# A change to a kernel

A Trainium2 kernel in Tile. Each change is traced through the code before it is run; then its result is given, and at the end why.

## The inputs

From the reference program:

~~~python
D_MODEL = 1024
BATCH = 1
SEQ = 128
DEPTH = 2
DEC_BATCH = 1
DEC_SEQ = 512
PAST_LEN = 128
GRID_W = 64
D_MIX = 1024
Q_BLK = 128
ROPE_BASE = 10000.0
NORM_EPS = 1e-6
NEG_INF = -1e30
F32 = jnp.float32
W_A = 256
H_A = 4
N_A = 64
LORA_W = 64
LORA_A = 64
GN_EPS = 64e-5
W_B = 256
H_B = 4
KV_B = 2
G_B = 2
HD_B = 64
WINDOW = 128
W_C = 256
NB_C = 4
BS_C = 64
CONV_W = 4
C_RG = 8.0
W_D = 256
H_D = 4
DQ_D = 32
HD_D = 64
PROJ_SIZES = (W_A, W_A, W_A, LORA_W, LORA_A, W_A,
              H_B * HD_B, KV_B * HD_B, KV_B * HD_B, W_B,
              W_C, W_C,
              H_D * 2 * DQ_D, H_D * 2 * DQ_D, H_D * HD_D, W_D)
P_TOTAL = 3456
kernel_name = 'hybrid_diffusion_prefix_step'
~~~

The reference program's inputs, by name, type and shape:

~~~text
x_prompt: float32 [1, 128, 1024]
x_sample: float32 [1, 512, 1024]
c: float32 [1, 1024]
cache_win_k: float32 [1, 2, 128, 2, 64]
cache_win_v: float32 [1, 2, 128, 2, 64]
cache_diff_k: float32 [1, 2, 128, 4, 2, 32]
cache_diff_v: float32 [1, 2, 128, 4, 64]
state_rwkv: float32 [1, 2, 2, 4, 64, 64]
state_lru: float32 [1, 2, 2, 256]
c_ctx: float32 [1024]
w_mod: float32 [2, 1024, 3072]
b_mod: float32 [2, 3072]
g_pre: float32 [2, 1024]
g_post: float32 [2, 1024]
w_in: float32 [2, 1024, 3456]
w_out: float32 [2, 1024, 1024]
rwkv_w0: float32 [2, 2, 256]
rwkv_w_up: float32 [2, 2, 64, 256]
rwkv_a0: float32 [2, 2, 256]
rwkv_a_up: float32 [2, 2, 64, 256]
rwkv_k_k: float32 [2, 256]
rwkv_k_a: float32 [2, 256]
rwkv_r_k: float32 [2, 4, 64]
rwkv_gn_g: float32 [2, 256]
rwkv_gn_b: float32 [2, 256]
win_sink: float32 [2, 4]
lru_conv_w: float32 [2, 4, 256]
lru_conv_b: float32 [2, 256]
lru_wa: float32 [2, 2, 4, 64, 64]
lru_ba: float32 [2, 2, 256]
lru_wx: float32 [2, 2, 4, 64, 64]
lru_bx: float32 [2, 2, 256]
lru_lambda: float32 [2, 2, 256]
diff_lambda: float32 [2, 4, 32]
diff_subln_g: float32 [2, 64]
~~~

## The kernel

This version passes the check below. Parts that the changes do not touch are left out, as marked.

~~~python
import itertools
import math
from contextlib import ExitStack, contextmanager
import numpy as np
import concourse.bass as bass
import concourse.tile as tile
from concourse import mybir
F32 = mybir.dt.float32
F32R = mybir.dt.float32r
I32 = mybir.dt.int32
AF = mybir.ActivationFunctionType
ALU = mybir.AluOpType
AX = mybir.AxisListType
PSUM = bass.MemoryType.PSUM
L = 2
D = 1024
T = 640
NT = 5
KC = 8
NCH = 10
EPS = 1e-6
C_ID = 0
C_AT = 128
C_WM = C_AT + 256
C_IND = C_WM + 256
C_SEL = C_IND + 2
C_C64 = C_SEL + 2
C_S64 = C_C64 + 256
C_C32 = C_S64 + 256
C_S32 = C_C32 + 128
C_EYE = C_S32 + 128
NCONST = C_EYE + 64
_o = 0
PCOL = {}
for _n, _w in [("gpre", 8), ("gpost", 8), ("bmod", 24), ("kk", 2), ("ka", 2), ("w0", 4), ("a0", 4), ("rk", 2),
               ("cw", 8), ("cb", 2), ("ba", 4), ("bx", 4), ("lam", 4), ("h0", 4), ("sub", 1),
               ("dl", 128), ("sink", 4)]:
    PCOL[_n] = _o
    _o += _w
NPAR = _o
DECAY = math.exp(-0.5)
U = 1280
SLOTS = {"HA": 4, "HB": 4, "WP": 3.2, "WQ": 3.2, "ZA": 4, "K": 4, "KPP": 0.2, "F": 14.2}
N_RAW = 2
RAW = 1024
f = lambda *us: tuple(("F", u) for u in us)
M_H = (("HA", 0), ("HB", 0))
M_WC = ((("WP", 0), ("WP", 1.6)), (("WQ", 0), ("WQ", 1.6)))
M_WF = ((("WP", 0), ("WP", 0.8)), (("WP", 1.6), ("WP", 2.4)))
M_SV, M_T1 = ("F", 0), f(13.2, 13.4, 13.6)
M_KF, M_RF, M_KK, M_WA = ("K", 0), ("K", 1), ("K", 2), ("K", 3)
M_TMO = 8
M_DQ = f(10, 11, 9)
M_ST = f(*(10 + 0.2 * k for k in range(10)))
M_LORA, M_SEG = ("F", 13.8), ("K", 3.5)
M_PT = (("ZA", 0), ("ZA", 0.5), ("ZA", 1), ("ZA", 1.5), ("ZA", 2), ("ZA", 2.5))
M_KR = (f(2, 3), f(4, 5))
M_AT = ("ZA", 0)
M_BKT = (f(4, 5), (("K", 0), ("K", 1)))
M_BK = (f(10, 11), f(6, 7))
M_KT = (("F", 6), ("K", 2))
M_X, M_IT, M_Z = (("F", 7), ("WQ", 2)), ((("KPP", 0), ("F", 7.8)), (("KPP", 0), ("WQ", 2.8))), (("F", 7), ("WQ", 2))
M_N = M_NT = f(12, 6)
M_NS, M_Y = (("WQ", 0), ("WQ", 2)), ("WQ", 1)
M_S, M_FIN = (("K", 2), ("K", 0)), ("K", 0.8)
M_SQ, M_GN, M_BON = ("WQ", 2), ("K", 2.4), ("WQ", 0)
M_MIX = (("K", 3), None, ("F", 12), ("F", 7))
M_EW = f(10, 10.4, 10.8, 11.2)
M_PK, M_CK, M_CKH, M_KPP = ("F", 13.2), ("WQ", 3), ("F", 13.95), ("KPP", 0)
M_QP, M_KP = (("ZA", 0), ("ZA", 2)), (("ZA", 1), ("ZA", 3))
M_E = (("K", 1), ("K", 1.5), ("F", 6), ("F", 6.5))
M_DSQ = ("F", 13.2)
M_CX, M_CV, M_LT, M_LH, M_LW = ("F", 2), ("F", 3.02), f(4.04, 4.54, 5.04) + (("K", 0),), ("K", 0.5), ("K", 2)
M_MS = ((("WQ", 0), ("WQ", 1)), (("HA", 0), ("HA", 1)), (("HA", 2), ("HA", 3)), (("HB", 0), ("HB", 1)))
M_WA_ = [("WP", 0), ("WP", 0.8), ("WP", 1.6), ("WP", 2.4), ("HB", 2), ("HB", 2.8)]
M_WB = [("ZA", 0), ("ZA", 0.8), ("ZA", 1.6), ("ZA", 2.4)]
M_YO = f(2, 2.8, 3.6, 4.4, 5.2)
M_GP = f(10, 11)
M_PX, M_HF = f(12, 12.8), f(8, 8.4, 9, 9.4)
M_X0, M_XN0, M_HF0, M_S80 = f(8, 8.8, 9.6, 10.4, 11.2), f(0, 0.8, 1.6, 2.4, 3.2), f(13, 13.4), f(12.8, 13.8)
M_MW0 = [("ZA", 0.8 * k) for k in range(5)] + [("K", 0.8 * k) for k in range(5)] + [("F", 4 + 0.8 * k) for k in range(5)]
del f
HP = 2000
E_BANKS = (6, 1), (2,), (7,)
CUT = 22
GATE = {0: (1, 0), 1: (1, 1), 2: (3, 0), 3: (3, 1), 6: (2, 0), 7: (2, 1), 13: (0, 0), 14: (0, 1)}
def _consts():
    c = np.zeros((128, NCONST), np.float32)
    c[:, C_ID:C_ID + 128] = np.eye(128, dtype=np.float32)
    s = (np.arange(128) % 64)[:, None]
    t = np.arange(64)[None]
    c[:, C_AT:C_AT + 256] = np.concatenate([s < t, s <= t, s > t, s >= t], 1)
    p = np.arange(128)
    c[:, C_WM:C_WM + 128] = np.where(p[None] >= p[:, None], 0.0, -1e30)
    c[:, C_WM + 128:C_WM + 256] = np.where(p[None] <= p[:, None], 0.0, -1e30)
    c[:, C_EYE:C_EYE + 64] = np.concatenate([np.eye(64), np.eye(64)], 0)
    c[:, C_IND] = p < 64
    c[:, C_IND + 1] = p >= 64
    for r in range(2):
        c[r::32, C_SEL + r] = 1.0
    tok = np.arange(512)
    pos = [(tok // 64).astype(np.float32), (tok % 64).astype(np.float32)]
    for dim, co, so in ((64, C_C64, C_S64), (32, C_C32, C_S32)):
        q = dim // 4
        inv = (np.float32(10000.0) ** (-np.arange(0, dim // 2, 2, dtype=np.float32) / np.float32(dim // 2))).astype(np.float32)
        cs, sn = [], []
        for ps in pos:
            ang = ps[:, None] * inv[None]
            cs += [np.cos(ang), np.cos(ang)]
            sn += [-np.sin(ang), np.sin(ang)]
        cs = np.concatenate(cs, 1).astype(np.float32)
        sn = np.concatenate(sn, 1).astype(np.float32)
        for i in range(4):
            c[:, co + i * dim:co + (i + 1) * dim] = cs[i * 128:(i + 1) * 128]
            c[:, so + i * dim:so + (i + 1) * dim] = sn[i * 128:(i + 1) * 128]
    return c
def _perm_gk(n0):
    i = np.arange(256).reshape(2, 2, 64)
    return n0 + i.transpose(1, 0, 2).reshape(-1)
TMC = 6
FMT = 15
def _col_order():
    r = np.arange
    ar, ak, av, wa, ag, bq, bk, bg, cx, cg, dq, dk, dv, dg = (
        0, 256, 512, 768, 896, 1152, 1408, 1664, 1920, 2176, 2432, 2688, 2944, 3200)
    tm = np.concatenate([r(bk, bk + 256), _perm_gk(bq), r(dk, dk + 256), r(dv, dv + 256), r(dq, dq + 256), r(av, av + 256)])
    fm = np.concatenate([_perm_gk(bg), r(dg, dg + 256), r(cx, cx + 256), r(cg, cg + 256),
                         r(ak, ak + 256), r(wa, wa + 128), r(ar, ar + 256), r(ag, ag + 256)])
    return tm, fm
def prepare(inp):
    f = lambda n: np.asarray(inp[n], np.float32)
    o = {}
    o["consts"] = _consts()
    o["x0"] = np.concatenate([f("x_sample")[0], f("x_prompt")[0]], 0)
    cc = np.stack([f("c")[0], f("c_ctx")], -1)
    o["cvec"] = np.ascontiguousarray(cc.reshape(KC, 128, 2).transpose(1, 0, 2))
    tm, fm = _col_order()
    w = f("w_in")
    def chunks(w, n):
        a = w.reshape(L, KC, 128, -1, n)
        return np.ascontiguousarray(a.transpose(0, 3, 2, 1, 4))
    o["w_tm"] = chunks(w[:, :, tm], 256)
    o["w_fm"] = chunks(w[:, :, fm], 128)
    rows = np.concatenate([np.arange(256), _perm_gk(256), np.arange(512, 1024)])
    o["w_o"] = chunks(f("w_out")[:, rows], 256)
    k = np.arange(D).reshape(KC, 1, 128)
    cols = np.concatenate([np.concatenate([k, D + k], 1).reshape(-1), 2 * D + np.arange(D)])
    o["w_m"] = chunks(f("w_mod")[:, :, cols], 256)
    par = np.zeros((L, 128, NPAR), np.float32)
    def put(n, a):
        par[:, :, PCOL[n]:PCOL[n] + a.shape[2]] = a
    fmv = lambda a: a.reshape(L, -1, 128).transpose(0, 2, 1)
    put("gpre", fmv(f("g_pre")))
    put("bmod", fmv(f("b_mod")))
    put("gpost", fmv(f("g_post")))
    put("kk", fmv(f("rwkv_k_k")))
    put("ka", fmv(f("rwkv_k_a")))
    put("w0", fmv(f("rwkv_w0").reshape(L, 512)))
    put("a0", fmv(f("rwkv_a0").reshape(L, 512)))
    put("rk", fmv(f("rwkv_r_k").reshape(L, 256)))
    put("cw", fmv(f("lru_conv_w").reshape(L, 1024)))
    put("cb", fmv(f("lru_conv_b")))
    put("ba", fmv(f("lru_ba").reshape(L, 512)))
    put("bx", fmv(f("lru_bx").reshape(L, 512)))
    put("lam", fmv(f("lru_lambda").reshape(L, 512)))
    put("h0", fmv(f("state_lru")[0].reshape(L, 512)))
    put("sub", np.tile(f("diff_subln_g"), (1, 2))[:, :, None])
    put("dl", np.broadcast_to(f("diff_lambda").reshape(L, 1, 128), (L, 128, 128)))
    sk = f("win_sink").reshape(L, 2, 2).transpose(0, 2, 1).reshape(L, 1, 4)
    put("sink", np.broadcast_to(sk, (L, 128, 4)))
    o["par"] = par
    o["rows"] = np.concatenate([f("rwkv_gn_g"), f("rwkv_gn_b")], 1)
    o["lora"] = np.ascontiguousarray(np.concatenate([f("rwkv_w_up"), f("rwkv_a_up")], 2).transpose(0, 2, 1, 3))
    lw = np.stack([f("lru_wa"), f("lru_wx")], 2)
    lw = lw.reshape(L, 2, 2, 2, 2, 64, 64).transpose(0, 4, 5, 1, 2, 3, 6)
    o["lruw"] = np.ascontiguousarray(lw.reshape(L, 128, 8, 64))
    st = f("state_rwkv")[0].reshape(L, 2, 2, 2, 64, 64)
    o["s0"] = np.ascontiguousarray(st.transpose(0, 3, 5, 1, 2, 4).reshape(L, 128, 4, 64))
    o["cwk"] = np.ascontiguousarray(f("cache_win_k")[0].reshape(L, 128, 128).transpose(0, 2, 1))
    o["cwv"] = np.ascontiguousarray(f("cache_win_v")[0].reshape(L, 128, 128))
    dk = f("cache_diff_k")[0].reshape(L, 128, 8, 32).transpose(0, 3, 2, 1)
    o["cdk"] = np.ascontiguousarray(np.concatenate([dk, dk, dk], 1))
    o["cdv"] = np.ascontiguousarray(f("cache_diff_v")[0].reshape(L, 128, 256))
    return o
OUTS = {"y": (T, D), "nwk": (L, 128, 128), "nwv": (L, 128, 128), "ndk": (L, 128, 256), "ndv": (L, 128, 256),
        "nsr": (L, 128, 4, 64), "nsl": (L, 128, 4)}
def finish(r):
    y = r["y"]
    sr = r["nsr"].reshape(L, 2, 64, 2, 2, 64).transpose(0, 3, 4, 1, 5, 2).reshape(1, L, 2, 4, 64, 64)
    sl = r["nsl"].reshape(L, 128, 2, 2).transpose(0, 2, 3, 1).reshape(1, L, 2, 256)
    c = np.ascontiguousarray
    return (c(y[512:])[None], c(y[:512])[None],
            r["nwk"].reshape(1, L, 128, 2, 64), r["nwv"].reshape(1, L, 128, 2, 64),
            r["ndk"].reshape(1, L, 128, 4, 2, 32), r["ndv"].reshape(1, L, 128, 4, 64), c(sr), c(sl))
class Net:
    def __init__(self, tc, es, I, O, dbg=None):
        self.tc, self.nc, self.I, self.O = tc, tc.nc, I, O
        self.dbg = dbg or {}
        nc = tc.nc
        self.V, self.A, self.G, self.P = nc.vector, nc.scalar, nc.gpsimd, nc.tensor
        self.pool = es.enter_context(tc.tile_pool(name="sb", bufs=1))
        self.ps = es.enter_context(tc.tile_pool(name="ps", bufs=1, space=PSUM))
        self.dram = es.enter_context(tc.tile_pool(name="dr", bufs=1, space=bass.MemoryType.DRAM))
        self.slots = {}
        self.banks = self.ps.tile([128, 8, 512], F32, name="banks")
        self.n = 0
        self.rot = {}
        self.sm_tag = "sm"
        self.t_banks = (4, 5)
    def sb(self, shape, tag, bufs=1, dt=F32):
        self.n += 1
        return self.pool.tile(list(shape), dt, tag=tag, bufs=bufs, name=f"{tag}_{self.n}")
    def new(self, *slots, dt=F32):
        for k in slots:
            self.n += 1
            self.slots[k] = dt, self.pool.tile([128, round(SLOTS[k] * U)], dt, tag=k, bufs=1, name=f"{k}_{self.n}")
    def at(self, place, shape, dt=F32):
        has, tile = self.slots[place[0]]
        o, n = round(place[1] * U), math.prod(shape[1:])
        assert o + n <= round(SLOTS[place[0]] * U), (place, shape)
        v = tile[0:shape[0], o:o + n]
        if dt != has:
            v = v.bitcast(dt)
        if len(shape) > 2:
            ax = "abcdef"[:len(shape) - 1]
            v = v.rearrange(f"p ({' '.join(ax)}) -> p {' '.join(ax)}", **dict(zip(ax, shape[1:])))
        return v
    def turn(self, key, places):
        k = self.rot.get(key, 0)
        self.rot[key] = k + 1
        return places[k % len(places)]
    def sm(self, shape, dt=F32):
        return self.sb(shape, self.sm_tag, 16 if self.sm_tag == "sm" else 12, dt)
    def psv(self, v, shape):
        v = v[0:shape[0], 0:math.prod(shape[1:])]
        if len(shape) > 2:
            ax = "abcdef"[:len(shape) - 1]
            v = v.rearrange(f"p ({' '.join(ax)}) -> p {' '.join(ax)}", **dict(zip(ax, shape[1:])))
        return v
    def bank(self, b, shape):
        return self.psv(self.banks[:, b, :], shape)
    def pair(self, b, shape=None):
        v = self.banks[:, b:b + 2, :]
        return v if shape is None else self.psv(v.rearrange("p a b -> p (a b)"), shape)
    def pg(self, shape):
        return self.bank(self.turn("g", (0, 1)), shape)
    def pt(self, shape):
        return self.bank(self.turn("t", self.t_banks), shape)
    def pr(self, shape):
        return self.bank(self.turn("r", self.r_banks), shape)
    def prp(self):
        return self.pair(self.turn("rp", self.r_pairs))
    def pp(self):
        return self.pair(self.turn("p", (4, 6)))
    def mm(self, out, lhsT, rhs, start=True, stop=True):
        self.P.matmul(out, lhsT, rhs, start=start, stop=stop)
    def dump(self, name, ap):
        if name in self.dbg:
            self.nc.sync.dma_start(self.dbg[name], ap)
    def rsqrt(self, out, x, scale, eps):
        V = self.V
        n = x.shape[-1]
        v, w, y = (self.sm([128, n]) for _ in range(3))
        V.tensor_scalar(v, x, scale, eps, op0=ALU.mult, op1=ALU.add)
        V.tensor_scalar(y.bitcast(I32), v.bitcast(I32), -0.5, float(0x5F3759DF), op0=ALU.mult, op1=ALU.add)
        V.tensor_scalar(w, v, -0.5, None, op0=ALU.mult)
        for it in range(3):
            q = self.sm([128, n])
            if n == 1:
                V.scalar_tensor_tensor(q, y, y, w, op0=ALU.mult, op1=ALU.mult)
            else:
                V.tensor_tensor(q, y, y, op=ALU.mult)
                V.tensor_tensor(q, q, w, op=ALU.mult)
# ... lines 274 to 277 left out
    def setup(self):
        nc, I = self.nc, self.I
        cv = self.sb([128, KC, 2], "cv")
        nc.sync.dma_start(cv, I["cvec"])
        self.c = self.sb([128, NCONST], "const")
        nc.sync.dma_start(self.c, I["consts"])
        self.ident = self.c[:, C_ID:C_ID + 128]
        self.cs = self.sb([128, KC, 32], "cs")
        self.G.memset(self.cs, 0.0)
        th = self.sb([128, KC, 2], "th")
        self.A.activation(th, cv, AF.Tanh, scale=0.5)
        h = self.sb([128, KC, 2], "th2")
        self.V.scalar_tensor_tensor(h, th, 1.0, cv, op0=ALU.add, op1=ALU.mult)
        self.V.tensor_scalar(self.cs[:, :, 0:2], h, 0.5, None, op0=ALU.mult)
        self.xd = self.dram.tile([T, D], F32, name="xd")
    def params(self, l):
        nc, I = self.nc, self.I
        p = self.sb([128, NPAR], "par", 2)
        nc.sync.dma_start(p, I["par"][l])
        return lambda n, j=0, w=1: p[:, PCOL[n] + j:PCOL[n] + j + w]
    def layer_weights(self, l):
        nc, I = self.nc, self.I
        self.lora = self.at(M_LORA, [128, 2, 256])
        nc.sync.dma_start(self.lora, I["lora"][l])
# ... lines 302 to 314 left out
    def mod_columns(self, s):
        ps = self.pg([128, 2, 2])
        for j in range(2):
            self.mm(ps[:, j, :], s[:, 128 * j:128 * j + 128], self.c[:, C_SEL:C_SEL + 2])
        return ps
    def modulation(self, l, par, start=False):
        V = self.V
        gmul, gadd = self.mod[l]
        for k in range(KC):
            self.mark("modulation")
            ps = self.mod_columns(self.mod_chunk(l, k, start))
            V.tensor_scalar(gadd[:, k, :], ps[:, 0, :], par("bmod", k), None, op0=ALU.add)
            t = self.sb([128, 2], "smm", 2)
            V.tensor_scalar(t, ps[:, 1, :], par("bmod", 8 + k), 1.0, op0=ALU.add, op1=ALU.add)
            V.tensor_scalar(gmul[:, k, :], t, par("gpre", k), None, op0=ALU.mult)
            yield
    def gates(self, l, par):
        gg = self.gg
        for i in range(4):
            self.mark("modulation")
            ps = self.mod_columns(self.mod_chunk(l, KC + i, False))
            for j in range(2):
                k = 2 * i + j
                self.V.tensor_scalar(gg[:, k, :], ps[:, j, :], par("bmod", 16 + k), par("gpost", k), op0=ALU.add, op1=ALU.mult)
            yield
    def mod_tiles(self, l):
        self.mod[l] = self.sb([128, KC, 2], "gmul", 2), self.sb([128, KC, 2], "gadd", 2)
    def gate_rows(self):
        self.gp = [self.at(u, [128, 1024]) for u in M_GP]
        for st in range(2):
            for q in range(2):
                ps = self.pg([128, 512])
                for k in range(4):
                    self.mm(ps[:, 128 * k:128 * k + 128], self.gg[:, 4 * q + k, st:st + 1].to_broadcast([128, 128]), self.ident)
                self.A.activation(self.gp[st][:, 512 * q:512 * q + 512], ps, AF.Copy)
    def norm(self, x, xn):
        ss = self.sm([128, 1])
        self.A.activation(xn, x, AF.Square, accum_out=ss)
        r = self.sm([128, 1])
        self.rsqrt(r, ss, 1.0 / D, EPS)
        self.V.tensor_scalar(xn, x, r, None, op0=ALU.mult)
    def modulate(self, i, xn, mod, places):
# ... lines 357 to 359 left out
        for q in range(2):
# ... lines 361 to 364 left out
            for k in range(4):
                kk = 4 * q + k
                self.A.activation(h[:, k, :], ps[:, k, :], AF.Identity,
                                  bias=gadd[:, kk, st:st + 1], scale=gmul[:, kk, st:st + 1])
            self.split(self.hhi[:, 4 * q:4 * q + 4, tk], self.hlo[:, 4 * q:4 * q + 4, tk], h)
    def split(self, hi, lo, x, eng=None):
        if eng == "act":
            self.A.activation(hi, x, AF.Copy)
        else:
            self.G.tensor_scalar(hi, x, 1.0, 0.0, op0=ALU.mult, op1=ALU.add)
        self.V.tensor_tensor(lo, x, hi.bitcast(F32), op=ALU.subtract)
    def raw(self):
        self.n += 1
        return self.pool.tile([128, RAW], F32, tag="raw", bufs=N_RAW, name=f"raw_{self.n}")
    def weight(self, pieces, hi, lo):
        for src, sel in pieces:
            k, n = src.shape[1:]
            w = self.raw()[:, 0:k * n].rearrange("p (k n) -> p k n", n=n)
            self.nc.sync.dma_start(w, src)
            self.split(sel(hi), sel(lo), w, "act")
        return hi, lo
    def w256(self, src):
        places = self.turn("wc", M_WC)
        if self.slots["WQ"][0] != F32R:
            places = M_WC[0]
        if isinstance(src, list):
            n = 128 * len(src)
            pieces = [(a, lambda t, j=j: t[:, :, 128 * j:128 * j + 128]) for j, a in enumerate(src)]
        else:
            n = 256
            pieces = [(src[:, 4 * j:4 * j + 4, :], lambda t, j=j: t[:, 4 * j:4 * j + 4, :]) for j in range(2)]
        return self.weight(pieces, *(self.at(u, [128, KC, n], F32R) for u in places))
    def w128(self, src):
        return self.weight([(src, lambda t: t)], *(self.at(u, [128, KC, 128], F32R) for u in self.turn("wf", M_WF)))
    def gemm_tm(self, ps, ahi, alo, w):
        hi, lo = w
        n = len(ahi)
        for k in range(n):
            self.mm(ps, ahi[k], hi[k], start=k == 0, stop=False)
            self.mm(ps, ahi[k], lo[k], start=False, stop=False)
            self.mm(ps, alo[k], hi[k], start=False, stop=k == n - 1)
    def gemm_fm(self, ps, w, j, half):
        hi, lo = w
        s = slice(320 * half, 320 * half + 320)
        c = slice(128 * j, 128 * j + 128)
        for k in range(KC):
            self.mm(ps, hi[:, k, c], self.hhi[:, k, s], start=k == 0, stop=False)
            self.mm(ps, hi[:, k, c], self.hlo[:, k, s], start=False, stop=False)
            self.mm(ps, lo[:, k, c], self.hhi[:, k, s], start=False, stop=k == KC - 1)
    def t1(self, shape):
        return self.at(self.turn("t1", M_T1), shape)
    def rope(self, E, dst, x, i, nh, dim, co, so):
        c = self.c
        cs = c[:, co + i * dim:co + (i + 1) * dim].unsqueeze(1).to_broadcast([128, nh, dim])
        sn = c[:, so + i * dim:so + (i + 1) * dim].rearrange("p (g t s) -> p g t s", g=2, t=2)
        t1 = dst.rearrange("p (h d) -> p h d", d=dim)
        t2 = self.t1([128, 2, nh, 2, dim // 4])
        E.tensor_tensor(t1, x.rearrange("p (h d) -> p h d", d=dim), cs, op=ALU.mult)
        xs = x.rearrange("p (h g t s) -> p t h g s", g=2, t=2, s=dim // 4)
        ds = dst.rearrange("p (h g t s) -> p t h g s", g=2, t=2, s=dim // 4)
        for t in range(2):
            E.tensor_tensor(t2[:, t], xs[:, 1 - t], sn[:, :, t, :].unsqueeze(1).to_broadcast([128, nh, 2, dim // 4]), op=ALU.mult)
            E.tensor_tensor(ds[:, t], ds[:, t], t2[:, t], op=ALU.add)
    def tm_alloc(self, l):
        I, nc = self.I, self.nc
# ... lines 430 to 434 left out
        self.qkv = self.dram.tile([3, 128, NT, 256], F32, tag="qkv", bufs=2, name=f"qkv_{self.n}")
        self.SV = self.at(M_SV, [128, NT, 2, 4, 64])
        ctx = self.sb([128, 2, 128], "ctx")
# ... lines 438 to 440 left out
    def tm_chunk(self, l, ch):
        w = [[t[:, k, :] for k in range(KC)] for t in self.w256(self.I["w_tm"][l, ch])]
        later = None
        for i in (4, 0, 1, 2, 3):
            self.mark("tm_chunk")
            tk = slice(i * 128, i * 128 + 128)
            ps = self.pg([128, 256])
            self.gemm_tm(ps, [self.hhi[:, k, tk] for k in range(KC)], [self.hlo[:, k, tk] for k in range(KC)], w)
            if later:
                later()
# ... lines 451 to 465 left out
            def rest():
                pt = self.pt([128, 128])
                self.P.transpose(pt, r, self.ident)
                A.activation(self.kT[:, i * 128:i * 128 + 128], pt, AF.Copy)
# ... lines 470 to 476 left out
            def rest():
                pt = self.pt([128, 2, 128])
                for g in range(2):
                    self.P.transpose(pt[:, g, :], r[:, 128 * g:128 * g + 128], self.ident)
                A.activation(self.qT[:, :, tk], pt, AF.Copy)
# ... lines 482 to 503 left out
    def fm(self, l, ts, w):
        for j, t in enumerate(ts):
            for half in range(2):
                ps = self.pg([128, 320])
                self.gemm_fm(ps, w, j, half)
                self.fm_evac(l, t, half, ps)
    def fm_evac(self, l, t, half, ps):
        A, V = self.A, self.V
# ... lines 512 to 526 left out
        elif t in (4, 5):
            if t == 4 and half == 0:
                self.cx = self.at(M_CX, [128, 2, 646])
                self.G.memset(self.cx, 0.0)
            m = t - 4
# ... lines 532 to 549 left out
    def window_probs(self, i, g):
        V, A = self.V, self.A
# ... lines 552 to 581 left out
    def window_values(self, i, g, n, lo, hi, e, s, es):
        V, A, P = self.V, self.A, self.P
# ... lines 584 to 618 left out
    def diff_lam(self, l, lam_init):
        V, A = self.V, self.A
        pr = self.at(M_CKH, [128, 2, 32])
        dl = self.par("dl", 0, 128).rearrange("p (a b c) -> p a b c", a=2, b=2)
        V.tensor_tensor(pr, dl[:, :, 0, :], dl[:, :, 1, :], op=ALU.mult)
        sm = self.sm([128, 2])
        V.reduce_sum(sm, pr, axis=AX.X)
        A.activation(sm, sm, AF.Exp)
        d = self.sm([128, 1])
        V.tensor_tensor(d, sm[:, 0:1], sm[:, 1:2], op=ALU.subtract)
        self.nlam = self.sb([128, 1], "nlam")
        V.tensor_scalar(self.nlam, d, -1.0, -lam_init, op0=ALU.mult, op1=ALU.add)
    def diff_pack(self, l, h):
        A, V, G, P = self.A, self.V, self.G, self.P
# ... lines 633 to 656 left out
        raw = self.at(M_CK, [96, 2, 128])
# ... lines 658 to 663 left out
    def diff_probs(self, h, i, qp, kp, kpp):
        V, A = self.V, self.A
# ... lines 666 to 669 left out
        sums = self.sm([128, 2])
        e = [self.at(self.turn("e", M_E), [128, 2, 320]) for m in range(2)]
        for m in range(2):
            ps = self.pair(4 + 2 * m)
# ... lines 674 to 680 left out
    def diff_values(self, h, i, e, sums):
        V, A, P = self.V, self.A, self.P
# ... lines 683 to 704 left out
    def diff(self, l, lam_init):
        V, G, P = self.V, self.G, self.P
        self.mark("diff")
        self.diff_lam(l, lam_init)
        self.dqt, self.dkt, self.dv = (self.at(u, [128, NT, 256]) for u in M_DQ)
        for j, t in enumerate((self.dqt, self.dkt, self.dv)):
            self.nc.sync.dma_start(t, self.qkv[j])
        self.dr0 = self.sb([128, 2, 2 * NT], "dr0")
        self.dvc = self.sb([128, 256], "ctx")
        self.nc.sync.dma_start(self.dvc, self.I["cdv"][l])
        self.dy = self.dqt
        last = None
        packs = self.diff_pack(l, 0)
        for h in range(4):
            for i in (4, 0, 1, 2, 3):
                self.mark("diff")
                u = self.diff_probs(h, i, *packs)
                if last:
                    self.diff_values(*last)
                last = u
                if h == 2 and i == 0:
                    self.diff_out(0, lam_init)
                if i == 2 and h < 3:
                    nxt = self.diff_pack(l, h + 1)
                yield
            packs = nxt
        self.mark("diff")
        self.diff_values(*last)
        self.diff_out(1, lam_init)
    def diff_out(self, m, lam_init):
        V, G, P = self.V, self.G, self.P
# ... lines 736 to 753 left out
    def lru(self, l):
        V, A, G = self.V, self.A, self.G
        self.mark("lru")
        cx = self.cx
        lruw = self.at(M_LW, [128, 8, 64])
        self.nc.sync.dma_start(lruw, self.I["lruw"][l])
        y = self.at(M_CV, [128, 2, 646])
        for m in range(2):
            V.tensor_scalar(y[:, m, 2:645], cx[:, m, 2:645], self.par("cw", 4 + m), self.par("cb", m),
# ... lines 763 to 782 left out
        sp4 = self.sb([128, 4], "sp4")
        V.tensor_scalar(sp4, sp2, 4.0, None, op0=ALU.mult)
        hb = self.sb([128, 8], "hb")
# ... lines 786 to 788 left out
        for m in range(2):
            h0 = self.at(M_LH, [128, T])
            for d in range(2):
                j = 2 * d + m
                t0_, t1_, a, q = (self.at(u, [128, T]) for u in M_LT)
                th = [t0_, t1_]
                for gate in range(2):
# ... lines 796 to 831 left out
    def rwkv_norm(self):
        V, A, G, P = self.V, self.A, self.G, self.P
# ... lines 834 to 867 left out
    def rwkv_pre(self, d):
        V, A, G = self.V, self.A, self.G
# ... lines 870 to 880 left out
        for m in range(2):
# ... lines 882 to 902 left out
            KR = self.KR[d, m] = self.at(M_KR[d][m], [128, NCH, 2, 64])
# ... lines 904 to 910 left out
            BK = self.bk[d, m] = self.at(M_BK[d][m], [128, NT, 4, 64])
# ... lines 912 to 920 left out
    def rwkv_mats(self, d):
        V = self.V
        AT = self.AT[d] = self.at(M_AT, [128, 2, NT, 4, 128])
# ... lines 924 to 935 left out
    def rwkv_ends(self, d):
        A, G, P = self.A, self.G, self.P
# ... lines 938 to 948 left out
    def rwkv_keys(self, d):
        A, P, AT, SV = self.A, self.P, self.AT[d], self.SV
        KT = self.KT = self.at(M_KT[d], [128, NT, 4, 64])
# ... lines 952 to 970 left out
    def rwkv_inv(self, d):
        V, A, G, nc = self.V, self.A, self.G, self.nc
        AT = self.AT[d]
        self.n += 1
        xd, nd, ntd = (self.dram.tile([80, 32, 32], F32, tag=f"inv{k}", bufs=2, name=f"inv{k}_{self.n}") for k in range(3))
# ... lines 976 to 980 left out
        X, N = self.at(M_X[d], [80, 32, 32]), self.at(M_N[d], [80, 32, 32])
# ... lines 982 to 984 left out
        for j in (range(31, 0, -1) if d == 0 else range(31)):
# ... lines 986 to 989 left out
            for cs, e in parts:
                n = cs.stop - cs.start
                if n > 0:
                    E = (G, V)[e]
# ... lines 994 to 1000 left out
        NT_ = self.at(M_NT[d], [128, 20, 32])
# ... lines 1002 to 1028 left out
    def step(self, d, c):
        return c if d == 0 else (7 - c if c < 8 else 17 - c)
    def rwkv_solve(self, d):
        V, A, G, P = self.V, self.A, self.G, self.P
        AT, KT, SV = self.AT[d], self.KT, self.SV
        NS = self.NS[d] = self.at(M_NS[d], [128, NCH, 2, 64])
# ... lines 1035 to 1038 left out
        for i0 in range(0, NT, 2):
# ... lines 1040 to 1062 left out
            for m in range(2):
                KR = self.KR[d, m][:, 2 * i0:2 * i0 + 2 * n].rearrange("q (i p) a t -> q p i a t", p=2)
# ... lines 1065 to 1086 left out
    def rwkv_chain(self, l):
        V, A, G, nc = self.V, self.A, self.G, self.nc
        S = self.S = [self.at(u, [128, 8, 2, 64]) for u in M_S]
        s0 = self.I["s0"][l].rearrange("p (d m) i -> p d m i", d=2)
        fin = self.at(M_FIN, [128, 2, 2, 64])
        for d in range(2):
            nc.sync.dma_start(S[d][:, 0], s0[:, d])
# ... lines 1094 to 1111 left out
            V.tensor_tensor(fin[:, d], ps[:, d], self.NS[d][:, 9 - d], op=ALU.add)
        nc.sync.dma_start(self.O["nsr"][l], fin.rearrange("p d m i -> p (d m) i"))
    def rwkv_read(self, l):
        V = self.V
        for i0, n in ((0, 4), (4, 1)):
            ps = self.prp().rearrange("q a (i m t) -> q a i m t", i=4, m=2)
            for i in range(i0, i0 + n):
                for hp in range(2):
                    for m in range(2):
                        rw = slice(64 * hp, 64 * hp + 64)
                        for p in range(2):
                            c = 2 * i + p
                            o = ps[64 * p:64 * p + 64, hp, i - i0, m, :]
                            if i < 4:
                                self.mm(o, self.KR[0, m][rw, c, 1, :], self.S[0][rw, self.step(0, c), m, :], start=True, stop=False)
                                self.mm(o, self.KR[1, m][rw, c, 1, :], self.S[1][rw, self.step(1, c), m, :], start=False, stop=True)
                            else:
                                d = 1 - p
                                self.mm(o, self.KR[d, m][rw, c, 1, :], self.NS[d][rw, 8 + d, m, :])
            yt = self.Y[:, i0:i0 + n, :].rearrange("p i (m h e) -> p i m h e", m=2, h=2)
            for hp in range(2):
                V.tensor_tensor(yt[:, :, :, hp, :], yt[:, :, :, hp, :], ps[:, hp, 0:n], op=ALU.add)
    def rwkv_out(self, l):
        V, A, G, P, nc = self.V, self.A, self.G, self.P, self.nc
        gn = self.at(M_GN, [128, 512])
        nc.sync.dma_start(gn, self.I["rows"][l, 0:512].partition_broadcast(128))
        gb = lambda o: gn[:, o:o + 256].unsqueeze(1).to_broadcast([128, NT, 256])
        bon = self.at(M_BON, [128, NT, 4, 64])
        for p in range(2):
            rw = slice(64 * p, 64 * p + 64)
            G.tensor_tensor(bon[rw], self.SV[rw, :, p], self.bon[rw].rearrange("p (i h) -> p i h", h=4).unsqueeze(3)
                            .to_broadcast([64, NT, 4, 64]), op=ALU.mult)
        bon = bon.rearrange("p i h e -> p i (h e)")
        G.tensor_tensor(bon, bon, gb(256), op=ALU.add)
        y = self.Y
        yv = y.rearrange("p i (h d) -> p (i h) d", d=64)
        bc = lambda z: z.unsqueeze(2).to_broadcast([128, 20, 64])
        mu = self.sm([128, 20])
        V.reduce_sum(mu, yv, axis=AX.X)
        V.tensor_scalar(mu, mu, 1.0 / 64, None, op0=ALU.mult)
        V.tensor_tensor(yv, yv, bc(mu), op=ALU.subtract)
        sq = self.at(M_SQ, [128, 20, 64])
        A.activation(sq, yv, AF.Square)
        ss = self.sm([128, 20])
        V.reduce_sum(ss, sq, axis=AX.X)
        rs = self.sm([128, 20])
        self.rsqrt(rs, ss, 1.0 / 64, 64e-5)
        V.tensor_tensor(yv, yv, bc(rs), op=ALU.mult)
        V.tensor_tensor(y, y, gb(0), op=ALU.mult)
        V.tensor_tensor(y, y, bon, op=ALU.add)
        for i in range(NT):
            pt = self.pr([128, 2, 128])
            for m in range(2):
                P.transpose(pt[:, m, :], y[:, i, 128 * m:128 * m + 128], self.ident)
            mx = self.mix[0][:, :, i * 128:(i + 1) * 128]
            V.scalar_tensor_tensor(mx, pt, 0.5, mx, op0=ALU.mult, op1=ALU.mult)
    def split_mix(self, b):
        hi, lo = (self.at(u, [128, 2, T], F32R) for u in M_MS[b])
        self.split(hi, lo, self.mix[b])
        return [hi[:, 0], hi[:, 1]], [lo[:, 0], lo[:, 1]]
    def w_out(self, l, n, b, place):
        hi, lo = (self.at((place[0], place[1] + u), [128, 2, 256], F32R) for u in (0, 0.4))
        return self.weight([(self.I["w_o"][l, n][:, 2 * b:2 * b + 2, :], lambda t: t)], hi, lo)
    def out_rest(self, l):
        mh, ml = [], []
        for b in (1, 2, 3):
            h, o = self.split_mix(b)
            mh, ml = mh + h, ml + o
        self.yo = [self.at(u, [128, 1024]) for u in M_YO]
        for n in range(4):
            w = [self.w_out(l, n, b, self.turn("wa", M_WA_)) for b in (1, 2, 3)]
            w = [[t[:, j] for q in w for t in (q[part],) for j in range(2)] for part in range(2)]
            for i in (4, 0, 1, 2, 3):
                tk = slice(i * 128, i * 128 + 128)
                ps = self.pg([128, 256])
                self.gemm_tm(ps, [a[:, tk] for a in mh], [a[:, tk] for a in ml], w)
                self.A.activation(self.yo[i][:, 256 * n:256 * n + 256], ps, AF.Copy)
    def out_rwkv(self, l, mod):
        w = [self.w_out(l, n, 0, M_WB[n]) for n in range(4)]
        w = [[[t[:, j] for j in range(2)] for t in q] for q in w]
        mh, ml = self.split_mix(0)
        for i in (4, 0, 1, 2, 3):
            tk = slice(i * 128, i * 128 + 128)
            ps = self.pair(self.turn("o", (0, 2)), [128, 4, 256])
            for n in range(4):
                self.gemm_tm(ps[:, n, :], [a[:, tk] for a in mh], [a[:, tk] for a in ml], w[n])
            y = self.yo[i]
            self.V.tensor_tensor(y, y, ps.rearrange("p a b -> p (a b)"), op=ALU.add)
            self.post(l, i, y, mod)
    def post(self, l, i, y, mod):
        V, A, nc = self.V, self.A, self.nc
        x = self.at(self.turn("px", M_PX), [128, 1024])
        nc.sync.dma_start(x, (self.I["x0"] if l == 0 else self.xd)[i * 128:(i + 1) * 128, :])
        ss = self.sm([128, 1])
        A.activation(self.pair(4, [128, 1024]), y, AF.Square, accum_out=ss)
        r = self.sm([128, 1])
        self.rsqrt(r, ss, 1.0 / D, EPS)
        V.scalar_tensor_tensor(y, y, r, self.gp[0 if i < 4 else 1], op0=ALU.mult, op1=ALU.mult)
        self.G.tensor_tensor(x, x, y, op=ALU.add)
        nc.sync.dma_start((self.xd if l + 1 < L else self.O["y"])[i * 128:(i + 1) * 128, :], x)
        if l + 1 < L:
            self.norm(x, y)
            self.modulate(i, y, mod, M_HF)
    def mark(self, label):
        pass
    def run(self):
        self._l = 0
        self.mark("setup")
        self.setup()
        par = self.params(0)
        self.new("F", "ZA", "K")
        xn = []
        for i in (4, 0, 1, 2, 3):
            x = self.at(M_X0[i], [128, 1024])
            self.nc.sync.dma_start(x, self.I["x0"][i * 128:(i + 1) * 128, :])
            xn.append((i, self.at(M_XN0[i], [128, 1024])))
            self.mark("prenorm")
            self.norm(x, xn[-1][1])
        self.mark("modulation")
        self.t_banks = (4, 5, 6, 7)
        self.mod = {}
        self.mod_tiles(0)
        for _ in self.modulation(0, par, True):
            pass
        self.mark("prenorm")
        self.new("HA", "HB", "WP", "WQ", dt=F32R)
        self.hhi, self.hlo = (self.at(u, [128, KC, T], F32R) for u in M_H)
        for i, z in xn:
            self.modulate(i, z, self.mod[0], M_HF0)
        for l in range(L):
            par = self.layer(l, par)
    def layer(self, l, par):
        lam_init = 0.8 - 0.6 * math.exp(-0.3 * l)
        I = self.I
        self._l = l
        self.par = par
        self.mix = {}
        self.rot = {}
        self.t_banks = (4, 5)
        self.r_banks, self.r_pairs = (2, 3, 6, 7), (2, 6)
        if l:
            self.new("ZA")
        self.new("KPP")
        self.layer_weights(l)
        self.tm_alloc(l)
        self.gg = self.sb([128, KC, 2], "gg")
        mods = [self.gates(l, par)]
        nxt = None
        if l + 1 < L:
            nxt = self.params(l + 1)
            self.mod_tiles(l + 1)
            mods.append(self.modulation(l + 1, nxt))
        mods = itertools.chain(*mods)
        self.mark("fm1")
        for ts in ((8, 9), (10, 11), (12,)):
            self.fm(l, ts, self.w256([I["w_fm"][l, t] for t in ts]))
        self.tm_chunk(l, 5)
        with self.first():
            self.mark("rwkv_norm")
            self.rwkv_norm()
            for name in ("pre", "mats", "ends", "inv", "keys"):
                self.stage(name, 0)
        self.sm_tag = "sm"
        for ch in (1, 0, 3, 4, 2):
            self.tm_chunk(l, ch)
            next(mods, None)
            next(mods, None)
        self.new("WQ")
        with self.first():
            self.stage("solve", 0)
        self.r_banks, self.r_pairs, self.t_banks = E_BANKS
        with self.first():
            for name in ("pre", "mats", "ends", "inv", "keys", "solve"):
                self.stage(name, 1)
        self.sm_tag = "smw"
        win = self.window(l)
        for t in (13, 14, 2, 3, 6, 7):
            for _ in range(2):
                next(win, None)
            self.mark("fm2")
            self.fm(l, (t,), self.w128(I["w_fm"][l, t]))
        for _ in win:
            pass
        for t in (0, 1):
            self.mark("fm2")
            self.fm(l, (t,), self.w128(I["w_fm"][l, t]))
        self.r_banks, self.r_pairs = (2, 3), (2,)
        with self.first():
            self.mark("rwkv_chain")
            self.rwkv_chain(l)
            self.mark("rwkv_read")
            self.rwkv_read(l)
            self.mark("rwkv_out")
            self.rwkv_out(l)
        for t in (4, 5):
            self.mark("fm2")
            self.fm(l, (t,), self.w128(I["w_fm"][l, t]))
        self.t_banks = (0, 1)
        self.sm_tag = "sm"
        self.new("ZA", "KPP", dt=F32R)
        lru = self.lru(l)
        for n, _ in enumerate(self.diff(l, lam_init)):
            if n % 4 == 3:
                next(lru, None)
        for _ in itertools.chain(lru, mods):
            pass
        self.t_banks = (4, 5, 6, 7)
        self.mark("out_rest")
        self.out_rest(l)
        self.mark("gate_rows")
        self.gate_rows()
        self.mark("out_rwkv")
        self.new("WQ", dt=F32R)
        self.t_banks = (6, 7)
        self.out_rwkv(l, self.mod.get(l + 1))
        return nxt
    @contextmanager
    def first(self):
        tag, self.sm_tag = self.sm_tag, "smr"
        with self.tc.high_priority(offset=HP):
            yield
        self.sm_tag = tag
    def stage(self, name, d):
        self.mark(f"rwkv_{name}{d}_")
        getattr(self, "rwkv_" + name)(d)
def body(tc, I, O, dbg=None):
    with ExitStack() as es:
        Net(tc, es, I, O, dbg).run()
def context(nc):
    return tile.TileContext(nc, schedule_with_timeline_sim=True)
def kernel(**inputs):
    import concourse.bacc as bacc
    from concourse.bass_utils import run_bass_kernel_spmd
    nc = bacc.Bacc("TRN2", target_bir_lowering=False, num_devices=1)
    arrays = prepare(inputs)
    I = {n: nc.dram_tensor(f"in_{n}", a.shape, F32, kind="ExternalInput").ap() for n, a in arrays.items()}
    O = {n: nc.dram_tensor(f"out_{n}", s, F32, kind="ExternalOutput").ap() for n, s in OUTS.items()}
    with context(nc) as tc:
        body(tc, I, O)
    r = run_bass_kernel_spmd(nc, [{f"in_{n}": a for n, a in arrays.items()}], core_ids=[0])
    return finish({n: r.results[0][f"out_{n}"] for n in OUTS})
~~~

## The check

Each version is built for the chip and then run in the instruction-level simulator with its race detector on. The run must end, and the outputs must be finite and agree with the reference within bounds. A version can fail by a data race, a semaphore race, a deadlock, NaN or inf, wrong values, a read of memory that it has not written, or a refusal by the build. The simulator fills memory that was never written with NaN and refuses most reads of bytes that still belong to an earlier tile. Tile gives a tile its slot at its first write; tiles of one tag take their slots in the order in which the code first writes them, while other ready work may be reordered; a deadlock over slots is found when the kernel is built. The race detector takes semaphore waits and drains, with what follows from them, as order. Queue order serves between TensorE's matmuls and transposes, except in the row-tile case below; on another engine it does not order a compute instruction's write after an earlier compute instruction's read, whatever the distance. It also counts as data races, when nothing orders them, two engines on one PSUM bank and 32-partition quadrant, reads included; two matmuls from different row tiles of one tiling mode into one bank and quadrant; and two Pool instructions in which different Q7 cores both read or both write the same 16 partitions, the cores being counted from each operand's start partition. A wait on an engine's compute instruction covers its earlier compute instructions. Most reads of SBUF or PSUM bytes last written under another tensor's name are refused, padding included.

## Change 1, to the kernel above

~~~diff
--- before.py
+++ after.py
@@ -62,15 +62,15 @@
 M_X, M_IT, M_Z = (("F", 7), ("WQ", 2)), ((("KPP", 0), ("F", 7.8)), (("KPP", 0), ("WQ", 2.8))), (("F", 7), ("WQ", 2))
 M_N = M_NT = f(12, 6)
 M_NS, M_Y = (("WQ", 0), ("WQ", 2)), ("WQ", 1)
-M_S, M_FIN = (("K", 2), ("K", 0)), ("K", 0.8)
-M_SQ, M_GN, M_BON = ("WQ", 2), ("K", 2.4), ("WQ", 0)
+M_S, M_FIN = (("K", 2.1), ("K", 0)), ("K", 0.8)
+M_SQ, M_GN, M_BON = ("WQ", 2), ("K", 2.5), ("WQ", 0)
 M_MIX = (("K", 3), None, ("F", 12), ("F", 7))
 M_EW = f(10, 10.4, 10.8, 11.2)
 M_PK, M_CK, M_CKH, M_KPP = ("F", 13.2), ("WQ", 3), ("F", 13.95), ("KPP", 0)
 M_QP, M_KP = (("ZA", 0), ("ZA", 2)), (("ZA", 1), ("ZA", 3))
-M_E = (("K", 1), ("K", 1.5), ("F", 6), ("F", 6.5))
+M_E = tuple(("HA", 0.5 * k) for k in range(8))
 M_DSQ = ("F", 13.2)
-M_CX, M_CV, M_LT, M_LH, M_LW = ("F", 2), ("F", 3.02), f(4.04, 4.54, 5.04) + (("K", 0),), ("K", 0.5), ("K", 2)
+M_CX, M_CV, M_LT, M_LH, M_LW = ("K", 1), ("HB", 0), tuple(("HB", 1.02 + 0.5 * k) for k in range(4)), ("HB", 3.1), ("K", 2.1)
 M_MS = ((("WQ", 0), ("WQ", 1)), (("HA", 0), ("HA", 1)), (("HA", 2), ("HA", 3)), (("HB", 0), ("HB", 1)))
 M_WA_ = [("WP", 0), ("WP", 0.8), ("WP", 1.6), ("WP", 2.4), ("HB", 2), ("HB", 2.8)]
 M_WB = [("ZA", 0), ("ZA", 0.8), ("ZA", 1.6), ("ZA", 2.4)]
@@ -1309,12 +1309,16 @@
         self.t_banks = (0, 1)
         self.sm_tag = "sm"
         self.new("ZA", "KPP", dt=F32R)
+        self.new("HA", "HB")
         lru = self.lru(l)
         for n, _ in enumerate(self.diff(l, lam_init)):
             if n % 4 == 3:
                 next(lru, None)
         for _ in itertools.chain(lru, mods):
             pass
+        self.new("HA", "HB", dt=F32R)
+        if l + 1 < L:
+            self.hhi, self.hlo = (self.at(u, [128, KC, T], F32R) for u in M_H)
         self.t_banks = (4, 5, 6, 7)
         self.mark("out_rest")
         self.out_rest(l)
~~~

### Trace

1. Hunks in order.
 - `M_S` entry 0 goes from K 2 to K 2.1, and `M_GN` from K 2.4 to K 2.5.
 - `M_E` goes from four places in K and F to eight in HA.
 - `M_CX` goes from F 2 to K 1; `M_CV`, `M_LT` and `M_LH` go to HB; `M_LW` goes from K 2 to K 2.1.
 - `layer` makes float32 tiles HA and HB before `lru`/`diff`, then F32R tiles of the same tags afterwards, and rebinds `self.hhi, self.hlo` when `l + 1 < L`.

2. Sizes in K, with U = 1280.
 - S[1] has 8*2*64 = 1024 elements, 0..1024. `M_FIN` is 1024..1280.
 - cx has 2*646 = 1292 elements, 1280..2572.
 - S[0] is 2688..3712. `gn` is 3200..3712. `lruw` has 512 elements, 2688..3200. mix[0] starts at 3840.
 - Does cx meet a live neighbour? FIN ends exactly at 1280, and `lruw` starts past 2572. `gn` lies over S[0], but it is loaded in `rwkv_out`, after `rwkv_read` has issued its reads of S; K is one tile, so the DMA gets a WAR wait. Closed.

3. Does S[0] at 2688..3712 newly clobber something? KT for d = 1 is K 2..3, or 2560..3840. The old S[0], 2560..3584, lay inside it too; the new one reaches further into the block for i = 4 (3584..3840). `rwkv_solve` takes `self.KT` before `rwkv_chain` starts, so its reads precede the S writes in code order. Part of `rwkv_chain` is left out; its printed lines name S, fin, NS and s0, not KT. Nothing printed breaks.

4. Lifetime of cx. `fm_evac` at `t == 4 and half == 0` memsets the whole view, after `rwkv_out`. BKT[1] at K 1 belongs to the earlier d = 1 stages. cx is read by `lru` through `cx[:, m, 2:645]`. The old `e` places K 1 and K 1.5 and the old `M_LT` place K 0 are gone, so `diff` no longer writes this range. The next layer's K writers come after `lru` in the code. The move holds.

5. Sizes in HA and HB, each 5120 elements.
 - `e` is [128, 2, 320], 640 elements; the eight places are 0, 640, ..., 4480, ending at exactly 5120.
 - y is 0..1292. LT starts at round(1305.6) = 1306, then 1946, 2586 and 3226, each 640 long: 1946, 2586, 3226 and 3866 are the ends. LH is 3968..4608.
 - The roundings touch without overlap, and `at` asserts the bounds. First trip of `diff` takes e places 0 and 1, the second 2 and 3, the fifth 0 and 1 again; `diff_values(*last)` runs one trip behind, so four trips of space exceed the two needed.

6. Are unwritten bytes of the new tiles read? `y[:, m, 2:645]` leaves columns 0, 1 and 645 unwritten. The layout 2 + 512 + 3 + 128 + 1 = 646 puts tokens at 2..513 and 517..644, within the written span. The remaining reads of y, and those of `e` for the shorter tile i = 4, are in left-out lines. In F or K a stale read would have gone unnoticed, here a read of bytes that the new tile has not written would in most cases be refused; no printed line makes one.

7. Does any old HA or HB view survive the first `new`? The last printed readers of `hhi`/`hlo` are `gemm_fm` for t = 4 and 5, before it. `gates` and `modulation` go through `mod_chunk`, left out; `mod_columns` reads only its result and `self.c`. `diff` and the printed part of `lru` name no `hhi`. After the second `new`, `split_mix` and `w_out` ask for F32R through `at` and get the new tile. `post` calls `modulate`, which writes the rebound `self.hhi`; without the rebinding it would have hit a released tile, and with it layer 1 reads the tile just written. For l = 1, `post` does not modulate.

8. Slot cycle? Float32 HA waits for the t = 4, 5 matmuls, whose weights take earlier `raw` tiles. F32R HB waits for the last `lru` readers. `out_rest` can hold both `raw` buffers for the places HB 2 and HB 2.8 while HB is busy, but the raws of earlier work are first written earlier, and `lru` as printed loads `lruw` without `raw`. The chain always points backwards in code order. No cycle.

9. F32R HA in `out_rest`: `M_MS` 1 and 2 fill HA 0..4; mix b = 3 takes HB 0..2, weights HB 2..3.6. Then `modulate` overwrites HA and HB in the same tiles, ordered after the `out_rest` matmuls as WAR.

10. Operand legality: `at` gives float32 views of float32 tiles for e and the lru scratch, and F32R views where `split` feeds matmuls. Offsets are multiples of 4 bytes, which meets the Trainium skill's SBUF rule that an operand starts at a multiple of its element size. PSUM use is unchanged.

11. Weighing: the riskiest access is the write of `hhi` by `post` after two tile changes, closed by `self.hhi, self.hlo = (self.at(u, [128, KC, T], F32R) for u in M_H)`. What remains is a possible read of padding in left-out lines. A pass is forecast.

Verdict before the run: it passes the check (chance of passing: 83 in 100).

### Result

The version passed the check.

## Why change 1 passed

A near version deadlocked:

~~~text
DeadlockException: Deadlock detected!
Tile hb_659_10444 (needed by I-10445, InstTensorScalarPtr from kernel.py::786) is waiting for a slot of tag 'hb' of pool 'sb' (bufs=1); all of that tag's slots are held by hb_264_4642.
Tile sp4_658_10442 (needed by I-10443, InstTensorScalarPtr from kernel.py::784) is waiting for a slot of tag 'sp4' of pool 'sb' (bufs=1); all of that tag's slots are held by sp4_263_4640.
Tile WQ_390_5889 (needed by I-5906, InstTensorScalarPtr from kernel.py::374) is waiting for a slot of tag 'WQ' of pool 'sb' (bufs=1); all of that tag's slots are held by WQ_150_2309.
[cut]
~~~

From that version to this one:

~~~diff
--- before.py
+++ after.py
@@ -1318,4 +1318,6 @@
             pass
         self.new("HA", "HB", dt=F32R)
+        if l + 1 < L:
+            self.hhi, self.hlo = (self.at(u, [128, KC, T], F32R) for u in M_H)
         self.t_banks = (4, 5, 6, 7)
         self.mark("out_rest")
~~~

The tightest place is the identity of the HA and HB tiles. `self.new("HA", "HB")` asks for their only slots (`bufs=1`) for `diff` and `lru`, and a tile gives up its slot only after all its accessors. That release rule is the tile framework's.

In layer 0, `out_rwkv` calls `post`, and `post` calls `modulate`, which writes `self.hhi` and `self.hlo`. The added `self.hhi, self.hlo = (self.at(u, [128, KC, T], F32R) for u in M_H)` points those writes at the newest F32R tiles. The earlier F32R tiles then end with their earlier readers, so the float32 tiles can follow.

The near version lacks that line. Its `modulate` still writes views of the tiles made in `run`, so those wait for `out_rwkv`, while `out_rwkv` needs `diff` and `lru`, which need the float32 tiles: a cycle.

The printed part of the message names no HA or HB tile. It fits the cycle: `hb` and `sp4`, both made in `lru`, stay held by `hb_264_4642` and `sp4_263_4640`, and a WQ tile waits for `WQ_150_2309`, likely because layer 0's `lru` and `diff` never finish. The runs differ in these two lines only, which ties the cycle to them.

On a chip. No chip run of this version is shown, and a pass in the simulator leaves that open.

The trace in hindsight. Step 7 decided it, by finding the rebinding line, and step 11 rightly ranked that write the riskiest. Step 7 is false where it says "without the rebinding it would have hit a released tile": the late write keeps the old tile from being released, and the near version deadlocked in the build. Steps 2 and 5 recount correctly, 3866 and 4608 included. Steps 3, 4, 6, 7 and 8 rest partly on left-out lines; the column layout in step 6 is a guess. The pass settles the padding doubt for the simulator, and that no slot cycle remains.

To carry over. When a single-slot tag is given a new tile in mid-kernel, look for every stored view of the old tile that later code still writes or reads. One such late access keeps the old tile's slot and can close a cycle with the work that needs the new tile.
